# A change to a kernel

A Trainium2 kernel in Tile. Each change is traced through the code before it is run; then its result is given, and at the end why.

## The inputs

From the reference program:

~~~python
D_MODEL = 2048
BATCH = 1
SEQ = 128
DEPTH = 1
DEC_BATCH = 1
DEC_SEQ = 512
PAST_LEN = 128
GRID_W = 64
MIX_W = D_MODEL
GROUP_W = MIX_W // 4
POOL_WINDOWS = (2, 4, 8, 16)
POOL_CH = GROUP_W // len(POOL_WINDOWS)
LRU_W = GROUP_W
LRU_BLOCKS = 8
LRU_BLOCK_W = LRU_W // LRU_BLOCKS
LRU_CONV = 4
LRU_C = 8.0
CM_W = GROUP_W
CM_CONV = 31
NA_HEADS = 8
NA_HEAD_DIM = GROUP_W // NA_HEADS
NA_KH = 8
NA_KW = 16
Q_BLOCK = 128
D_FF = ((8 * D_MODEL // 3 + 255) // 256) * 256
N_MOD = 6
P_POOL = 0
P_LRU_X = P_POOL + GROUP_W
P_LRU_G = P_LRU_X + LRU_W
P_CM = P_LRU_G + LRU_W
P_QKV = P_CM + 2 * CM_W
D_IN = P_QKV + 3 * GROUP_W
EPS = 1e-6
NEG_INF = -1e30
kernel_name = 'hybrid_pool_lru_conv_natten_prefix_step'
~~~

The reference program's inputs, by name, type and shape:

~~~text
x_prompt: float32 [1, 128, 2048]
x_sample: float32 [1, 512, 2048]
cache_k: float32 [1, 1, 128, 8, 64]
cache_v: float32 [1, 1, 128, 8, 64]
state_lru: float32 [1, 1, 2, 512]
c: float32 [1, 2048]
c_ctx: float32 [2048]
w_ada: float32 [1, 2048, 12288]
b_ada: float32 [1, 12288]
g_pre_mix: float32 [1, 2048]
g_post_mix: float32 [1, 2048]
g_pre_ffn: float32 [1, 2048]
g_post_ffn: float32 [1, 2048]
w_in: float32 [1, 2048, 4096]
pool_w: float32 [1, 4, 128, 128]
pool_scale: float32 [1, 512]
lru_conv_w: float32 [1, 4, 512]
lru_conv_b: float32 [1, 512]
lru_gate_w: float32 [1, 2, 2, 8, 64, 64]
lru_gate_b: float32 [1, 2, 2, 512]
lru_lambda: float32 [1, 2, 512]
cm_dw_w: float32 [1, 31, 512]
cm_dw_b: float32 [1, 512]
cm_ln_g: float32 [1, 512]
cm_ln_b: float32 [1, 512]
cm_pw_w: float32 [1, 512, 512]
cm_pw_b: float32 [1, 512]
na_rpb: float32 [1, 8, 15, 31]
w_out: float32 [1, 2048, 2048]
ffn_w1: float32 [1, 2048, 5632]
ffn_w3: float32 [1, 2048, 5632]
ffn_w2: float32 [1, 5632, 2048]
~~~

## The kernel

This version passes the check below. Parts that the changes do not touch are left out, as marked.

~~~python
from contextlib import ExitStack
import concourse.bass as bass
import concourse.tile as tile
from concourse import mybir
from concourse._compat import with_exitstack
F32 = mybir.dt.float32
F32R = mybir.dt.float32r
AF = mybir.ActivationFunctionType
ALU = mybir.AluOpType
AX = mybir.AxisListType
P = 128
D = 2048
TP = 128
TS = 512
T = TP + TS
NT = T // P
KD = D // P
KH = 4
NFF = 44
CF = 4
NC = NFF // CF
XA = 384
EPS = 1e-6
GW = 64
WINDOWS = (2, 4, 8, 16)
SEQS = ((0, TP), (TP, TS))
V_GPM, V_GPF, V_PS, V_LCW, V_LCB, V_LGB, V_LAM, V_H0 = 0, 16, 32, 36, 52, 56, 72, 80
V_DWW, V_DWB, V_LNG, V_LNB, V_PWB, V_BADA = 88, 212, 216, 220, 224, 228
NV = 228 + 96
def f32(ap):
    return ap.bitcast(F32)
class Stream:
    def __init__(self, nc, pools, part_pools):
        self.nc, self.pools, self.part_pools = nc, pools, part_pools
        self.items, self.pieces = [], []
        self.loaded = self.cut = self.at = 0
        self.ahead = 0
        self.out = {k: 0 for k in pools}
        self.part_out = [0] * len(part_pools)
        self.raw, self.parts = {}, {}
    def add(self, src, dims, split, where="raw"):
        j = len(self.items)
        self.items.append((src, dims, split, where))
        self.pieces += [(j, 0), (j, 1)] if split else [(j, None)]
    @staticmethod
    def size(dims):
        n = 1
        for x in dims:
            n *= x
        return n
    def view(self, t, dims):
        v = t[:, 0:self.size(dims)]
        if len(dims) == 2:
            v = v.rearrange("p (a b) -> p a b", a=dims[0])
        if len(dims) == 3:
            v = v.rearrange("p (a b c) -> p a b c", a=dims[0], b=dims[1])
        return v
    def load(self):
        while self.loaded < len(self.items):
            src, dims, split, where = self.items[self.loaded]
            pool, most = self.pools[where]
            if self.out[where] >= most:
                return
            t = pool().tile([P, 1024], F32, tag="raw", name=f"raw{self.loaded}")
            self.nc.sync.dma_start(out=self.view(t, dims), in_=src)
            self.raw[self.loaded] = t
            self.out[where] += 1
            self.loaded += 1
    def cut_ahead(self, upto):
        while self.cut <= upto and self.cut < len(self.pieces):
# ... lines 71 to 74 left out
            if split:
# ... lines 76 to 82 left out
                hi = pool.tile([P, 512], F32R, tag="hi", name=f"hi{self.cut}")
                lo = pool.tile([P, 512], F32R, tag="lo", name=f"lo{self.cut}")
                self.nc.scalar.copy(hi[:, 0:n], t)
                self.nc.vector.tensor_tensor(out=lo[:, 0:n], in0=t, in1=f32(hi[:, 0:n]), op=ALU.subtract)
                self.parts[self.cut] = (hi, lo, i)
                self.part_out[i] += 1
                if half:
                    self.raw.pop(j)
                    self.out[where] -= 1
            self.cut += 1
    def take(self, hold=0):
        i = self.at
        for j in [j for j in self.parts if j < i - hold]:
            self.part_out[self.parts.pop(j)[2]] -= 1
        for j in [j for j in self.raw if not self.items[j][2] and j < self.pieces[i][0]]:
            self.raw.pop(j)
            self.out[self.items[j][3]] -= 1
        self.load()
        self.cut_ahead(i)
        self.load()
        self.cut_ahead(i + self.ahead)
        self.load()
        self.at += 1
        j, half = self.pieces[i]
        src, dims, split, where = self.items[j]
        if split:
            hi, lo, _ = self.parts[i]
            d = (dims[0] // 2,) + tuple(dims[1:])
            return self.view(hi, d), self.view(lo, d)
        return self.view(self.raw[j], dims)
@with_exitstack
def backbone(ctx: ExitStack, tc: tile.TileContext, a, outs):
    nc = tc.nc
    y_all, o_k, o_v, o_st = outs
    pool = lambda name, bufs=1, **kw: ctx.enter_context(tc.tile_pool(name=name, bufs=bufs, **kw))
# ... lines 118 to 122 left out
    resid = rctx.enter_context(tc.tile_pool(name="resid", bufs=1, side="right"))
    ps = pool("ps", 8, space=bass.MemoryType.PSUM)
    dram = pool("dram", 1, space=bass.MemoryType.DRAM)
    def bank(name):
        return ps.tile([P, 512], F32, tag="b", name=name)
    def mm(out, lhsT, rhs, start, stop):
        nc.tensor.matmul(out=out, lhsT=lhsT, rhs=rhs, start=start, stop=stop)
    vec = const.tile([P, NV], F32, name="vec")
    cst = const.tile([P, P + 96], F32, name="cst")
    ident = cst[:, 0:P]
    ones = const.tile([P, 1], F32, name="ones")
    eps = const.tile([P, 1], F32, name="eps")
    cs = const.tile([P, KD, 32], F32, name="cs")
    S1 = const.tile([P, KD, 2], F32, name="S1")
    H1 = const.tile([P, KD, 2], F32, name="H1")
    S2 = const.tile([P, KD, 2], F32, name="S2")
    H2 = const.tile([P, KD, 2], F32, name="H2")
    gm1 = const.tile([P, 512], F32, name="gm1")
    gm2 = const.tile([P, 512], F32, name="gm2")
    lc = const.tile([P, 2, 8], F32, name="lc")
    sm = const.tile([P, 8, 8], F32, name="sm")
    ssq = const.tile([P, NT, 8], F32, name="ssq")
    smallp = pool("smallp")
    mask = cst[:, P:P + 96].rearrange("p (t j) -> p t j", t=3)
    RhG = [resid.tile([P, 4, T], F32R, name=f"RhG{k}") for k in range(KD // 4)]
    RlG = [resid.tile([P, 4, T], F32R, name=f"RlG{k}") for k in range(KD // 4)]
    Rh = [RhG[k // 4][:, k % 4, :] for k in range(KD)]
    Rl = [RlG[k // 4][:, k % 4, :] for k in range(KD)]
    HALF = (slice(0, XA), slice(XA, T))
    pools = {}
    def scope(name, bufs=1, **kw):
        c = ExitStack()
        return c.enter_context(tc.tile_pool(name=name, bufs=bufs, **kw)), c
    def small(name):
        return smallp.tile([P, 1], F32, tag="r", name=name, bufs=12)
    def rsqrt_steps(r, v, t):
        nc.scalar.activation(out=r, in_=v, func=AF.Sqrt)
        nc.vector.reciprocal(out=r, in_=r)
        yield
        nc.vector.tensor_tensor(out=t, in0=v, in1=r, op=ALU.mult)
        nc.vector.tensor_tensor(out=t, in0=t, in1=r, op=ALU.mult)
        yield
        nc.vector.tensor_scalar(out=t, in0=t, scalar1=-0.5, scalar2=1.5, op0=ALU.mult, op1=ALU.add)
        nc.vector.tensor_tensor(out=r, in0=r, in1=t, op=ALU.mult)
    def rsqrt(r, v, t):
        for _ in rsqrt_steps(r, v, t):
            pass
    def token_sum(b, src, first, last):
        for t in range(NT):
            mm(b[:, t:t + 1], src[:, t * P:(t + 1) * P], ones, first, last)
    def spread(v, name):
        bs = [bank(name + "a"), bank(name + "b")]
        for t in range(NT):
            b, c = (bs[0], t) if t < 3 else (bs[1], t - 3)
            mm(b[:, c * P:(c + 1) * P], v[:, t:t + 1].to_broadcast([P, P]), ident, True, True)
        return bs
    ud = dram.tile([32, P, T], F32, name="ud")
    x2d = dram.tile([NT, P, D], F32, name="x2d")
    more = {"n": 0}
    class Count:
        def __init__(self, key):
            self.key = key
        def __gt__(self, n):
            return more[self.key] > n
# ... lines 187 to 189 left out
    ada6 = w_ada.rearrange("(k p) (m c) -> k p m c", p=P, m=6)
    def ada_item(m0, sub, k):
        return (ada6[k, :, m0:m0 + 2, sub * 512:(sub + 1) * 512], (2, 512), False, "ada" if m0 == 0 else "raw")
    def gate_item(m, half, k):
        return (ada6[k, :, m, half * 1024:(half + 1) * 1024], (1024,), False)
    order = []
    for i in range(4):
        order += [("ca", i, 12 + i), ("cg", i, 16 + i)]
    for i in range(4):
        order += [("lx", i, 4 + i), ("lg", i, 8 + i)]
    for i in range(4):
        order += [("q", i, 20 + i), ("k", i, 24 + i), ("v", i, 28 + i)]
    for i in range(4):
        order += [("pl", i, i)]
    KC0 = 4
    TAPS = 3
    N_KEPT = 8
    first_order = [order[n][2] for n in range(31, -1, -1)]
    def step(items, emit):
        for it in items:
            st.add(*it)
        return emit
    def add(pairs):
        return [step(items, emit) for items, emit in pairs]
    def merge(main, side, upto=None):
        upto = upto or len(main)
        out, j = [], 0
        for i, m in enumerate(main):
            out.append(m)
            e = min(len(side), (len(side) * (i + 1) + upto - 1) // upto)
            out += side[j:e]
            j = e
        return out + side[j:]
    fillers = []
    def advance(n=1):
        for _ in range(n):
            for f in list(fillers):
                try:
                    next(f)
                except StopIteration:
                    fillers.remove(f)
    def drain():
        while fillers:
            advance()
    acc_bank = {}
    def ada_steps(m0, sub, dS, dH, vg, then=None):
        def one(k):
            def emit():
                g = st.take()
                if k == 0:
                    acc_bank[m0, sub] = bank(f"ada{m0}_{sub}")
                b = acc_bank[m0, sub]
                for j in range(4):
                    mm(b[32 * j:32 * j + 32, 0:256], cs[:, k, :],
                       g[:, j // 2, 256 * (j % 2):256 * (j % 2) + 256], k == 0, k == KD - 1)
                if k == KD - 1:
                    fillers.append(ada_end(m0, sub, dS, dH, vg, then))
            return [ada_item(m0, sub, k)], emit
        return [one(k) for k in range(KD)]
    def ada_end(m0, sub, dS, dH, vg, then):
        b = acc_bank.pop((m0, sub))
        t = rowp.tile([P, 512], F32, tag="row", name=f"am{m0}_{sub}")
        (nc.vector.tensor_copy if m0 == 0 else nc.scalar.copy)(t[:, 0:256], b[:, 0:256])
        yield
        pt = bank(f"at{m0}_{sub}")
# ... lines 255 to 258 left out
        for m, q0, dst in ((m0, 0, dH), (m0 + 1, 2, dS)):
            bias = vec[:, V_BADA + 16 * m + 4 * sub:V_BADA + 16 * m + 4 * sub + 4].rearrange(
                "p (j b o) -> p j b o", b=2, o=1)
            nc.vector.tensor_tensor(
                out=dst[:, ks, :].rearrange("p (j b) c -> p j b c", b=2),
                in0=pv[:, q0:q0 + 2, :, 0:2], in1=bias.to_broadcast([P, 2, 2, 2]), op=ALU.add)
        nc.vector.tensor_scalar(out=dS[:, ks, :], in0=dS[:, ks, :], scalar1=1.0, scalar2=None, op0=ALU.add)
        nc.vector.tensor_tensor(
            out=dS[:, ks, :], in0=dS[:, ks, :],
            in1=vec[:, vg + 4 * sub:vg + 4 * sub + 4].rearrange("p (k o) -> p k o", o=1).to_broadcast([P, 4, 2]),
            op=ALU.mult)
        if then is not None:
            for k in range(4 * sub, 4 * sub + 4):
                then(k)
                yield
    def gate_steps(m, dst, row):
        def one(k, half):
            def emit():
                if k == 0 and half == 0:
                    acc_bank[m] = bank(f"gate{m}")
                if k == KD - 4 and half == 0:
                    rws = [rowp.tile([P, 512], F32, tag="row", name=f"row{m}_{i}") for i in range(2)]
                    for i in range(2):
                        nc.gpsimd.dma_start(out=rws[i], in_=a["rows"][row, i])
                    acc_bank[m, "rows"] = rws
                b = acc_bank[m]
                g = st.take()
                for j in range(2):
                    q = 2 * half + j
                    mm(b[32 * q:32 * q + 32, :], cs[:, k, :], g[:, 512 * j:512 * j + 512],
                       k == 0, k == KD - 1)
                if k == KD - 1 and half == 1:
                    b = acc_bank.pop(m)
                    rws = acc_bank.pop((m, "rows"))
                    nc.vector.tensor_tensor(out=dst, in0=b, in1=rws[0], op=ALU.add)
                    nc.vector.tensor_tensor(out=dst, in0=dst, in1=rws[1], op=ALU.mult)
            return [gate_item(m, half, k)], emit
        return [one(k, half) for k in range(KD) for half in range(2)]
# ... lines 297 to 299 left out
    def gemm_b(b0, b1, hi, lo, ks, first, last):
        for kk, k in enumerate(ks):
            s0, s1 = first and kk == 0, last and kk == len(ks) - 1
            for w, r, x, y in ((hi, Rh, s0, False), (hi, Rl, False, False), (lo, Rh, False, s1)):
                if b0 is not None:
                    mm(b0[:, 0:XA], w[:, kk, :], r[k][:, 0:XA], x, y)
                if b1 is not None:
                    mm(b1[:, 0:T - XA], w[:, kk, :], r[k][:, XA:T], x, y)
    def sb(name):
        return pools["s"].tile([P, T], F32, tag="s", name=name)
    def part_load(n):
        if n >= N_KEPT and n < 32:
            f = order[n][2]
            t = sb(f"u{f}")
            nc.sync.dma_start(out=t, in_=ud[f])
            parts[f] = t
    def first_step(i):
        fs = first_order[2 * i:2 * i + 2]
        def emit(e):
            hi, lo = st.take()
            f = fs[e]
            b0, b1 = bank(f"w{f}a"), bank(f"w{f}b")
            gemm_b(b0, b1, hi[:, 0], lo[:, 0], range(KC0), True, True)
            t = sb(f"u{f}")
            nc.scalar.copy(t[:, 0:XA], b0[:, 0:XA])
            nc.scalar.copy(t[:, XA:T], b1[:, 0:T - XA])
            if 2 * i + e < 32 - N_KEPT:
                nc.gpsimd.dma_start(out=ud[f], in_=t)
            else:
                parts[f] = t
            advance()
        src = a["w_in"][i * 2:i * 2 + 2, :, 0:KC0, :].rearrange("f p k c -> p f k c")
        def both():
            emit(0)
            emit(1)
        return [(src, (2, KC0, P), True)], both
    def last_step(n):
        kind, i, f = order[n]
        def emit(g):
            if g == 0:
                part_load(n + 1)
                acc_bank["w"] = (bank(f"w{f}a"), bank(f"w{f}b"))
            b0, b1 = acc_bank["w"]
            k0 = KC0 + 6 * g
            hi, lo = st.take()
            gemm_b(b0, b1, hi, lo, range(k0, k0 + 3), g == 0, False)
            advance()
            hi, lo = st.take()
            gemm_b(b0, b1, hi, lo, range(k0 + 3, k0 + 6), False, g == 1)
            if g == 1:
                t = parts.pop(f)
                if kind == "q":
                    o = sb(f"q{i}")
                    nc.vector.tensor_tensor(out=o[:, 0:P], in0=b0[:, 0:P], in1=t[:, 0:P], op=ALU.add)
                    ov = o[:, P:T].rearrange("p (t r c) -> p r t c", t=4, r=8)
                    tv = t[:, P:T].rearrange("p (r t c) -> p r t c", t=4, r=8)
                    nc.vector.tensor_tensor(
                        out=ov[:, 0:4], in0=b0[:, P:XA].rearrange("p (r t c) -> p r t c", t=4, r=4),
                        in1=tv[:, 0:4], op=ALU.add)
                    nc.vector.tensor_tensor(
                        out=ov[:, 4:8], in0=b1[:, 0:T - XA].rearrange("p (r t c) -> p r t c", t=4, r=4),
                        in1=tv[:, 4:8], op=ALU.add)
                    t = o
                else:
                    nc.vector.tensor_tensor(out=t[:, 0:XA], in0=b0[:, 0:XA], in1=t[:, 0:XA], op=ALU.add)
                    nc.vector.tensor_tensor(out=t[:, XA:T], in0=b1[:, 0:T - XA], in1=t[:, XA:T], op=ALU.add)
                    if kind == "cg":
                        nc.scalar.activation(out=t, in_=t, func=AF.Sigmoid)
                u[kind, i] = t
                ready[kind, i] = True
        it = lambda g: [(a["w_in"][31 - n, :, KC0 + 6 * g:KC0 + 6 * g + 6, :], (6, P), True)]
        return [(it(0), lambda: emit(0)), (it(1), lambda: emit(1))]
    def put_y(k, b0, b1, func, bias, scale):
        tmp = sb(f"y{k}")
        for b, s in ((b0, HALF[0]), (b1, HALF[1])):
            n = s.stop - s.start
            kw = {} if bias is None else {"bias": bias}
            nc.scalar.activation(out=Rh[k][:, s], in_=b[:, 0:n], func=func, scale=scale, **kw)
            nc.scalar.activation(out=tmp[:, s], in_=b[:, 0:n], func=func, scale=scale, **kw)
        nc.vector.tensor_tensor(out=Rl[k], in0=tmp, in1=f32(Rh[k]), op=ALU.subtract)
    def put_f32(k, t):
        nc.scalar.copy(Rh[k], t)
        nc.vector.tensor_tensor(out=Rl[k], in0=t, in1=f32(Rh[k]), op=ALU.subtract)
    Y_CM, Y_POOL, Y_ATT, Y_LRU = 0, 4, 8, 12
    row_of = {Y_POOL: 0, Y_LRU: 4, Y_CM: 8, Y_ATT: 12}
    y_att, y_lru = {}, {}
    def attention():
        raws, combs, vtoks, kvps = {}, {}, {}, {}
        def load_raw(hp):
            r_ = sb(f"rpb{hp}")[:, 0:512].rearrange("p (e x) -> p e x", e=2)
            nc.gpsimd.dma_start(out=r_, in_=a["rpb"][:, 2 * hp:2 * hp + 2, :])
            raws[hp] = r_
        def pre(hp):
            r_ = raws.pop(hp)
            comb = pools["x"].tile([P, 3, 512], F32, tag="comb", name=f"comb{hp}")
# ... lines 395 to 413 left out
            vtok = pools["x"].tile([P, 8, P], F32, tag="vtok", name=f"vtok{hp}", bufs=2)
            kvp = pools["x"].tile([P, 2, P], F32, tag="kvp", name=f"kvp{hp}", bufs=2)
# ... lines 416 to 431 left out
        def cols(t):
            return (0, 24) if t == 0 else (16 * t - 8, 24 if t == 3 else 32)
        def score(hp, t):
# ... lines 435 to 447 left out
            prs = [pools["x"].tile([P, 384], F32, tag="pr", name=f"pr{hp}_{t}_{e}", bufs=2) for e in range(2)]
            s4s = [pools["x"].tile([P, 4], F32, tag="s4", name=f"s4{hp}_{t}_{e}", bufs=6) for e in range(2)]
# ... lines 450 to 481 left out
        def turn(hp, t, prs):
            res = []
            for e in range(2):
                pr = prs[e]
                pb = bank(f"pt{hp}_{t}_{e}")
                pt = pools["x"].tile([P, 384], F32, tag="ptt", name=f"ptt{hp}_{t}_{e}", bufs=2)
# ... lines 488 to 550 left out
    def conv():
        for i in range(4):
# ... lines 553 to 559 left out
            side = pools["x"].tile([P, T], F32, tag="side", name=f"side{i}", bufs=2)
# ... lines 561 to 564 left out
            for n, d in enumerate([d for d in range(-15, 16) if d]):
                for s0, m in SEQS:
# ... lines 567 to 571 left out
                    else:
                        t = pools["x"].tile([P, TS], F32, tag="tap", name=f"tap{i}_{n}_{s0}", bufs=4)
# ... lines 574 to 580 left out
    def conformer_end():
        pw = pools["x"].tile([P, 4, 512], F32, tag="pw", name="pw")
# ... lines 583 to 607 left out
        v, rs, t = sb("cv"), sb("crs"), sb("crt")
# ... lines 609 to 617 left out
        for _ in range(2):
# ... lines 619 to 650 left out
        def mix_(g):
            o = outs_.pop(g)
            bs = [bank(f"pl{g}a"), bank(f"pl{g}b")]
            for h, s in enumerate(HALF):
                mm(bs[h][:, 0:s.stop - s.start], pwt[:, g, :], o[:, s], True, True)
            put_y(Y_POOL + g, bs[0], bs[1], AF.Copy, None, vec[:, V_PS + g:V_PS + g + 1])
# ... lines 657 to 666 left out
    def lru():
        x_ = pools["x"]
        xb, hf, gws, ri, ms_ = {}, {}, {}, {}, {}
        def load_gw(d):
            for g in range(2):
                gw = sb(f"gw{d}{g}")[:, 0:512].rearrange("p (i c) -> p i c", i=4)
                nc.gpsimd.dma_start(out=gw, in_=a["gate_w"][:, 8 * d + 4 * g:8 * d + 4 * g + 4, :])
                gws[d, g] = gw
        def gates(d, i):
            for g in range(2):
                idx = (d * 2 + g) * 4 + i
                bs = [bank(f"lg{idx}a"), bank(f"lg{idx}b")]
                for h, s in enumerate(HALF):
                    mm(bs[h][:, 0:s.stop - s.start], gws[d, g][:, i, :], xb[i][:, s], True, True)
                o = x_.tile([P, T], F32, tag="l", name=f"lr{idx}", bufs=8)
                for h, s in enumerate(HALF):
                    nc.scalar.activation(out=o[:, s], in_=bs[h][:, 0:s.stop - s.start], func=AF.Sigmoid,
                                         bias=vec[:, V_LGB + idx:V_LGB + idx + 1])
                ri[i, g] = o
        def decays(d, i):
            c = d * 4 + i
            m_ = sb(f"lm{c}")
            nc.scalar.activation(out=m_, in_=ri[i, 0], func=AF.Tanh, scale=lc[:, 1, c:c + 1])
            nc.scalar.activation(out=ri[i, 0], in_=ri[i, 0], func=AF.Exp, scale=lc[:, 0, c:c + 1])
            nc.gpsimd.tensor_tensor(out=ri[i, 1], in0=ri[i, 1], in1=xb[i], op=ALU.mult)
            if d == 1:
                xb.pop(i)
            ms_[i] = m_
        def scan(d, i):
# ... lines 696 to 699 left out
            for s0, n in SEQS:
                s = slice(s0, s0 + n) if d == 0 else (
                    slice(s0 + n - 1, s0 - 1 if s0 else None, -1))
                init = vec[:, V_H0 + d * 4 + i:V_H0 + d * 4 + i + 1] if s0 else 0.0
                nc.vector.tensor_tensor_scan(out=h[:, s], data0=a_[:, s], data1=m_[:, s], initial=init,
                                             op0=ALU.mult, op1=ALU.add)
            e = TP - 1 if d == 0 else 0
            nc.gpsimd.dma_start(out=o_st[d, i * P:(i + 1) * P].rearrange("(p o) -> p o", o=1), in_=h[:, e:e + 1])
            if d == 0:
                hf[i] = h
            else:
                nc.gpsimd.tensor_tensor(out=hf[i], in0=hf[i], in1=h, op=ALU.add)
                nc.gpsimd.tensor_tensor(out=hf[i], in0=hf[i], in1=u.pop(("lg", i)), op=ALU.mult)
                y_lru[i] = hf.pop(i)
        load_gw(0)
        for i in range(4):
            while not ready.get(("lx", i)):
                yield
            x = u.pop(("lx", i))
            o = sb(f"xb{i}")
            w = vec[:, V_LCW + 4 * i:V_LCW + 4 * i + 4]
# ... lines 721 to 728 left out
            xb[i] = o
            x = None
            yield
            if i:
# ... lines 733 to 736 left out
        for d in range(2):
# ... lines 738 to 742 left out
            for i in range(4):
                nc.scalar.activation(out=ms_[i], in_=ms_[i], func=AF.Sqrt)
            yield
            if d == 0:
                while not ready.get(("lg", 3)):
                    yield
                for i in range(4):
                    nc.scalar.activation(out=u["lg", i], in_=u["lg", i], func=AF.Gelu_apprx_tanh)
                for i in range(4):
                    scan(0, i)
# ... lines 753 to 762 left out
    def mixers():
        pools["x"], c = scope("mixp")
        yield from conv()
        yield from conformer_end()
        c.close()
        pools["x"], c = scope("lrup")
        yield from lru()
        c.close()
        pools["x"], c = scope("attp")
        yield from attention()
        c.close()
# ... lines 774 to 777 left out
    nc.vector.memset(ones, 1.0)
    nc.vector.memset(eps, EPS)
    pools["s"], s_ctx = scope("sp", 24)
    pools["ada"], ada_ctx = scope("adap", 5)
# ... lines 782 to 784 left out
    nc.scalar.activation(out=cs.rearrange("p k (r c) -> p k r c", c=2), in_=ctv.to_broadcast([P, KD, 16, 2]),
                         func=AF.Silu)
    xt = []
    for k in range(KD):
        t = sb(f"xT{k}")
        nc.sync.dma_start(out=t, in_=a["xT"][k])
        xt.append(t)
    def h_low(k):
        nc.vector.tensor_tensor(out=Rl[k], in0=xt[k], in1=f32(Rh[k]), op=ALU.subtract)
        xt[k] = None
    def h_make(k):
        t = xt[k]
        for cond, s in ((0, slice(0, TP)), (1, slice(TP, T))):
            nc.vector.tensor_scalar(out=t[:, s], in0=t[:, s], scalar1=S1[:, k, cond:cond + 1],
                                    scalar2=H1[:, k, cond:cond + 1], op0=ALU.mult, op1=ALU.add)
        nc.scalar.copy(Rh[k], t)
        if k % 4:
            h_low(k - 1)
        if k % 4 == 3:
            h_low(k)
    def norms():
        for k in range(4, KD):
            nc.vector.tensor_tensor(out=xt[k], in0=xt[k], in1=rs1, op=ALU.mult)
            if k % 2:
                yield
    p_ada0 = add(ada_steps(0, 0, S1, H1, V_GPM, h_make))
    ada1 = [x for sub in (1, 2, 3) for x in ada_steps(0, sub, S1, H1, V_GPM, h_make)]
    p_c0 = add(merge([first_step(i) for i in range(16)], ada1, 14))
    rest = gate_steps(2, gm1, 0)
    for sub in range(4):
        rest += ada_steps(3, sub, S2, H2, V_GPF)
    p_c1 = add(merge([x for n in range(32) for x in last_step(n)], rest))
    is_main = [not any(e is y for _, y in rest) for e in p_c1]
    kgroups = []
    for y0 in (Y_CM, Y_LRU, Y_ATT, Y_POOL):
        for h in range(2):
            kgroups.append((y0 + 2 * h, row_of[y0] // 2 + h))
    wbank, mix, gbank = {}, {}, {}
    def wout_step(n, gi, ts):
        y0, kg = kgroups[gi]
        def emit():
            if gi == 0:
                for t in ts:
                    wbank[t] = bank(f"wo{n}_{t}")
            for kk in range(2):
                hi, lo = st.take()
                k = y0 + kk
                s0, s1 = gi == 0 and kk == 0, gi == 7 and kk == 1
                for t in ts:
                    tt = slice(t * P, (t + 1) * P)
                    mm(wbank[t], Rh[k][:, tt], hi[:, 0, :], s0, False)
                    mm(wbank[t], Rh[k][:, tt], lo[:, 0, :], False, False)
                    mm(wbank[t], Rl[k][:, tt], hi[:, 0, :], False, s1)
                    if s1:
                        b = wbank.pop(t)
                        cc = slice(n * 512, n * 512 + 512)
                        if t not in mix:
                            mix[t] = pools["x"].tile([P, D], F32, tag="mix", name=f"mix{t}", bufs=5)
                        nc.vector.tensor_copy(mix[t][:, cc], b)
                        jk = pools["x"].tile([P, 512], F32, tag="jk", name=f"jk{n}_{t}")
                        nc.scalar.activation(out=jk, in_=b, func=AF.Square, accum_out=ssq[:, t, n:n + 1])
                advance(2 if ts == (3, 4) else 1)
        src = w_out[kg * 256:(kg + 1) * 256, n * 512:(n + 1) * 512].rearrange("(k p) c -> p k c", p=P)
        return [(src, (2, 512), True)], emit
    gate2 = gate_steps(5, gm2, 1)
    p_wo = [add([wout_step(0, gi, range(NT)) for gi in range(8)])]
    p_wo.append(add(merge([wout_step(1, gi, range(NT)) for gi in range(8)], gate2[0:8])))
    p_wo.append(add(merge([wout_step(2, gi, range(NT)) for gi in range(8)], gate2[8:16])))
    p_wo.append(add(merge([wout_step(3, gi, (0, 1, 2)) for gi in range(8)], gate2[16:20])))
    p_wo.append(add(merge([wout_step(3, gi, (3, 4)) for gi in range(8)], gate2[20:32])))
    gh, gl, acc, hb, late = {}, {}, {}, {}, []
    def ff1_step(f, which, kh, part="XY"):
        wsrc = w1 if which == 0 else w3
        def emit():
            key = f, which
            if kh == 0:
                b = hb.get(key, [None, None])
                for i, p_ in enumerate("XY"):
                    if p_ in part:
                        b[i] = bank(f"h{which}_{f}{p_}")
                hb[key] = b
            b0, b1 = hb[key]
            for h in range(2):
                hi, lo = st.take()
                k0 = kh * 8 + h * 4
                gemm_b(b0 if "X" in part else None, b1 if "Y" in part else None, hi, lo,
                       range(k0, k0 + 4), k0 == 0, k0 == 12)
                advance(1)
            if kh == 1 and "Y" in part:
                hb.pop(key)
                fp = pools["x"]
                if which == 0:
                    s = fp.tile([P, T], F32, tag="si", name=f"si{f}", bufs=2)
                    nc.scalar.activation(out=s[:, 0:XA], in_=b0[:, 0:XA], func=AF.Silu)
                    nc.scalar.activation(out=s[:, XA:T], in_=b1[:, 0:T - XA], func=AF.Silu)
                    hb["s"] = s
                else:
                    s = hb["s"]
                    nc.vector.tensor_tensor(out=s[:, 0:XA], in0=b0[:, 0:XA], in1=s[:, 0:XA], op=ALU.mult)
                    nc.vector.tensor_tensor(out=s[:, XA:T], in0=b1[:, 0:T - XA], in1=s[:, XA:T], op=ALU.mult)
                    gh[f] = fp.tile([P, T], F32R, tag="gh", name=f"gh{f}", bufs=6)
                    gl[f] = fp.tile([P, T], F32R, tag="gl", name=f"gl{f}", bufs=6)
                    nc.scalar.copy(gh[f], s)
                    nc.vector.tensor_tensor(out=gl[f], in0=s, in1=f32(gh[f]), op=ALU.subtract)
        return [(wsrc[f, :, kh * 8:kh * 8 + 8, :], (8, P), True)], emit
    def ff2_step(c, n, kg):
        r0 = (c * CF + 2 * kg) * P
        cc = slice(n * 512, n * 512 + 512)
        last = c == NC - 1
        by_tile = last and n >= 2
        def evac(t, n):
            b = wbank.pop(t)
            cc = slice(n * 512, n * 512 + 512)
            if c == 0:
                if t not in acc:
                    acc[t] = pools["x"].tile([P, D], F32, tag="acc", name=f"acc{t}", bufs=5)
                nc.scalar.copy(acc[t][:, cc], b)
            else:
                nc.vector.tensor_tensor(out=acc[t][:, cc], in0=b, in1=acc[t][:, cc], op=ALU.add)
            if last:
                jk = pools["x"].tile([P, 512], F32, tag="jk", name=f"jf{n}_{t}")
                nc.scalar.activation(out=jk, in_=acc[t][:, cc], func=AF.Square, accum_out=ssq[:, t, n:n + 1])
                nc.vector.tensor_tensor(out=acc[t][:, cc], in0=acc[t][:, cc], in1=G2[:, 0 if t == 0 else 1, cc],
                                        op=ALU.mult)
                if n == 3:
                    final(t)
        def part(t, kk, hi, lo):
            tt = slice(t * P, (t + 1) * P)
            f = c * CF + kk
            mm(wbank[t], gh[f][:, tt], hi[:, 0, :], kk == 0, False)
            mm(wbank[t], gh[f][:, tt], lo[:, 0, :], False, False)
            mm(wbank[t], gl[f][:, tt], hi[:, 0, :], False, kk == 3)
        def emit():
            for h in range(2):
                kk = 2 * kg + h
                if by_tile:
                    late.append(st.take(hold=len(late)))
                    continue
                hi, lo = st.take()
                for t in range(NT):
                    if kk == 0:
                        wbank[t] = bank(f"f2_{c}_{n}_{t}")
                    part(t, kk, hi, lo)
                    if kk == 3:
                        evac(t, n)
                advance(1)
            if len(late) == 8:
                for t in range(NT):
                    for i in range(8):
                        if i % 4 == 0:
                            wbank[t] = bank(f"f2l_{i}_{t}")
                        part(t, i % 4, *late[i])
                        if i % 4 == 3:
                            evac(t, 2 + i // 4)
        return [(w2[r0:r0 + 256, cc].rearrange("(k p) c -> p k c", p=P), (2, 512), True)], emit
    def final(t):
        rs = rms_scale(t, 4, f"f{t}")
        for n in range(4):
            cc = slice(n * 512, n * 512 + 512)
            if n == 0:
                nc.gpsimd.tensor_scalar(out=acc[t][:, cc], in0=acc[t][:, cc], scalar1=rs, scalar2=None, op0=ALU.mult)
                nc.gpsimd.tensor_tensor(out=acc[t][:, cc], in0=acc[t][:, cc], in1=x2s[t][:, cc], op=ALU.add)
            else:
                nc.vector.scalar_tensor_tensor(out=acc[t][:, cc], in0=acc[t][:, cc], scalar=rs, in1=x2s[t][:, cc],
                                               op0=ALU.mult, op1=ALU.add)
            if n % 2:
                cw = slice((n - 1) * 512, (n + 1) * 512)
                nc.sync.dma_start(out=y_all[t * P:(t + 1) * P, cw], in_=acc[t][:, cw])
    def rms_scale(t, n, name, at=0):
        v, r, w = small("v" + name), small("r" + name), small("w" + name)
        nc.vector.tensor_reduce(out=v, in_=ssq[:, t, at:at + n], axis=AX.X, op=ALU.add)
        nc.vector.tensor_scalar(out=v, in0=v, scalar1=1.0 / D, scalar2=EPS, op0=ALU.mult, op1=ALU.add)
        rsqrt(r, v, w)
        return r
    def gate_bank(gm, cond, n):
        b = bank(f"gb{cond}_{n}")
        mm(b, ident[:, 32 * n + cond:32 * n + cond + 1].to_broadcast([P, P]), gm, True, True)
        return b
    def gate_rows(gm, to):
        for cond in to:
            for n in range(4):
                nc.scalar.copy(to[cond][:, n * 512:(n + 1) * 512], gate_bank(gm, cond, n))
            yield
    XYF = [(0, 0), (0, 1), (1, 0), (1, 1)]
    p_x = add([ff1_step(f, wh, kh, "X") for f, wh in XYF for kh in range(2)])
    p_y = add([ff1_step(f, wh, kh, "Y") for f, wh in XYF for kh in range(2)])
    ff = []
    for c in range(NC + 1):
        g1 = []
        if c < NC:
            for f in range(c * CF, c * CF + CF):
                if f >= 2:
                    g1 += [ff1_step(f, wh, kh) for wh in range(2) for kh in range(2)]
        g2 = [] if c == 0 else [ff2_step(c - 1, n, kg) for n in range(4) for kg in range(2)]
        if c < NC:
            ff.append(add(g1[0:4] + g2 + g1[4:]))
        else:
            ff.append(add(g2))
    def run(lst):
        for e in lst:
            e()
    def decay():
        lam = vec[:, V_LAM:V_LAM + 8]
        z, s_, q_, p_, m_ = (sm[:, i, :] for i in range(5))
        nc.vector.tensor_scalar(out=m_, in0=lam, scalar1=-1.0, scalar2=None, op0=ALU.mult)
        nc.vector.tensor_tensor(out=z, in0=lam, in1=m_, op=ALU.max)
        yield
        nc.scalar.activation(out=z, in_=z, func=AF.Exp, scale=-1.0)
        nc.vector.tensor_scalar(out=s_, in0=z, scalar1=2.0, scalar2=None, op0=ALU.add)
        yield
        nc.vector.reciprocal(out=s_, in_=s_)
# ... lines 996 to 1000 left out
        for n in (13, 11, 9, 7, 5, 3, 1):
            nc.vector.tensor_tensor(out=p_, in0=p_, in1=q_, op=ALU.mult)
            nc.vector.tensor_scalar(out=p_, in0=p_, scalar1=1.0 / n, scalar2=None, op0=ALU.add)
            yield
        nc.vector.tensor_tensor(out=p_, in0=p_, in1=s_, op=ALU.mult)
        nc.vector.tensor_scalar(out=m_, in0=m_, scalar1=0.0, scalar2=None, op0=ALU.max)
        yield
        nc.vector.scalar_tensor_tensor(out=p_, in0=p_, scalar=2.0, in1=m_, op0=ALU.mult, op1=ALU.add)
        nc.vector.tensor_scalar(out=lc[:, 0, :], in0=p_, scalar1=-8.0, scalar2=None, op0=ALU.mult)
        yield
        nc.vector.tensor_scalar(out=lc[:, 1, :], in0=p_, scalar1=4.0, scalar2=0.0, op0=ALU.mult, op1=ALU.max)
# ... lines 1012 to 1015 left out
    for k in range(KD):
        sq = sb(f"sq{k}")
        nc.scalar.activation(out=sq, in_=xt[k], func=AF.Square)
        if k:
            nc.vector.tensor_tensor(out=sq, in0=sq, in1=sq_, op=ALU.add)
        sq_ = sq
    run(p_ada0[:5])
    token_sum(b, sq_, True, True)
    v1, r1, w1_ = (sm[:, 5 + i, 0:NT] for i in range(3))
    nc.vector.tensor_scalar(out=v1, in0=b[:, 0:NT], scalar1=1.0 / D, scalar2=EPS, op0=ALU.mult, op1=ALU.add)
    rsqrt(r1, v1, w1_)
    for h, b in enumerate(spread(r1, "rs1")):
        nc.scalar.copy(rs1[:, HALF[h]], b[:, 0:HALF[h].stop - HALF[h].start])
    for k in range(4):
        nc.vector.tensor_tensor(out=xt[k], in0=xt[k], in1=rs1, op=ALU.mult)
    run(p_ada0[5:])
    advance(3)
    st.cut_ahead(st.at + 1)
    drain()
    st.ahead = 12
    fillers += [norms(), decay()]
    run(p_c0)
    drain()
    ada_ctx.close()
    fillers += [mixers()]
    pool_f = pooling()
    for e, main in zip(p_c1, is_main):
        e()
        if main:
            advance()
            if ready.get(("v", 3)) and pool_f not in fillers and not ready.get("pool"):
                fillers.append(pool_f)
                ready["pool"] = True
    ready["w_in"] = True
    for i in range(4):
        put_f32(Y_LRU + i, y_lru.pop(i))
    run(p_wo[0][0:4])
    drain()
    for i in range(4):
        put_f32(Y_ATT + i, y_att.pop(i))
    s_ctx.close()
    pools["x"], x_ctx = scope("xp")
    pools["part"], part_ctx = scope("partx", 4)
    more["n"] = 4
    run(p_wo[0][4:])
    run(p_wo[1])
    G = pools["x"].tile([P, D], F32, tag="G", name="G")
    fillers.append(gate_rows(gm1, {1: G}))
    run(p_wo[2])
    drain()
    dgs = {}
    def chain_a(t):
        xp = pools["x"]
        rs = rms_scale(t, 4, f"m{t}")
        for n in range(4):
            cc = slice(n * 512, n * 512 + 512)
            x = xp.tile([P, 512], F32, tag="xt", name=f"xm{t}_{n}", bufs=5)
            nc.sync.dma_start(out=x, in_=a["x"][t * P:(t + 1) * P, cc])
            g = G[:, cc] if t else gate_bank(gm1, 0, n)
            nc.vector.scalar_tensor_tensor(out=mix[t][:, cc], in0=mix[t][:, cc], scalar=rs, in1=g,
                                           op0=ALU.mult, op1=ALU.mult)
            e = nc.gpsimd if n % 2 == 0 else nc.vector
            e.tensor_tensor(out=mix[t][:, cc], in0=mix[t][:, cc], in1=x, op=ALU.add)
            if n == 1:
                yield
        nc.gpsimd.dma_start(out=x2d[t], in_=mix[t])
        for n in range(4):
            cc = slice(n * 512, n * 512 + 512)
            jk = xp.tile([P, 512], F32, tag="jk", name=f"jm{n}_{t}")
            nc.scalar.activation(out=jk, in_=mix[t][:, cc], func=AF.Square, accum_out=ssq[:, t, 4 + n:5 + n])
        yield
        r2 = rms_scale(t, 4, f"n{t}", 4)
        dg = xp.tile([P, P], F32, tag="dg", name=f"dg{t}", bufs=2)
        nc.vector.tensor_scalar(out=dg, in0=ident, scalar1=r2, scalar2=None, op0=ALU.mult)
        dgs[t] = dg
        yield
    def chain_b(t):
        cond = 0 if t == 0 else 1
        xp = pools["x"]
        dg = dgs.pop(t)
        tt = slice(t * P, (t + 1) * P)
        for kq in range(4):
            b = bank(f"tp{t}_{kq}")
            for j in range(4):
                k = 4 * kq + j
                mm(b[:, j * P:(j + 1) * P], mix[t][:, k * P:(k + 1) * P], dg, True, True)
            for j in range(4):
                k = 4 * kq + j
                bb = b[:, j * P:(j + 1) * P]
                tmp = xp.tile([P, P], F32, tag="tm", name=f"tm{t}_{k}", bufs=4)
                nc.scalar.activation(out=Rh[k][:, tt], in_=bb, func=AF.Identity, scale=S2[:, k, cond:cond + 1],
                                     bias=H2[:, k, cond:cond + 1])
                nc.vector.tensor_scalar(out=tmp, in0=bb, scalar1=S2[:, k, cond:cond + 1],
                                        scalar2=H2[:, k, cond:cond + 1], op0=ALU.mult, op1=ALU.add)
                nc.vector.tensor_tensor(out=Rl[k][:, tt], in0=tmp, in1=f32(Rh[k][:, tt]), op=ALU.subtract)
            yield
    def chains(ts):
        yield from chain_a(ts[0])
        for i, t in enumerate(ts):
            if i + 1 < len(ts):
                yield from chain_a(ts[i + 1])
            yield from chain_b(t)
    run(p_wo[3])
    fillers.append(chains((0, 1, 2)))
    run(p_wo[4])
    drain()
    fillers.append(chains((3, 4)))
    run(p_x[:-1])
    more["n"] = 0
    run(p_x[-1:])
    drain()
    part_ctx.close()
    x_ctx.close()
    pools["x"], f_ctx = scope("fp")
    run(p_y)
    for c in range(NC):
        run(ff[c])
    rctx.close()
    tailp, t_ctx = scope("tailp", side="right")
    G2 = tailp.tile([P, 2, D], F32, name="G2")
    x2s = []
    for t in range(NT):
        x = tailp.tile([P, D], F32, name=f"x2_{t}")
        nc.gpsimd.dma_start(out=x, in_=x2d[t])
        x2s.append(x)
    fillers.append(gate_rows(gm2, {c: G2[:, c, :] for c in range(2)}))
    pools["part"], part_ctx = scope("partx2", 4, side="right")
    more["n"] = 4
    run(ff[NC])
    more["n"] = 0
    part_ctx.close()
    t_ctx.close()
    f_ctx.close()
    ms.__exit__(None, None, None)
_IN_ORDER = (
    [3, 2, 1, 0] + [x + i for i in range(3, -1, -1) for x in (28, 24, 20)]
    + [x + i for i in range(3, -1, -1) for x in (8, 4)] + [x + i for i in range(3, -1, -1) for x in (16, 12)]
)
_CONST = {}
def _constants():
    import numpy as np
    if not _CONST:
        m = np.full((8, 16, 3, 32), -1e30, np.float32)
        for ty, t in enumerate((0, 1, 3)):
            for cl in range(16):
                s = min(max(16 * t + cl - 8, 0), 48) - (16 * t - 8)
                m[:, cl, ty, s:s + 16] = 0.0
        _CONST["cst"] = np.concatenate([np.eye(128, dtype=np.float32), m.reshape(128, 96)], axis=1)
        inv = np.zeros((4, 640), np.float32)
        for g, w in enumerate(WINDOWS):
# ... lines 1166 to 1171 left out
def _layout(x):
    import numpy as np
    A = {k: np.asarray(v) for k, v in x.items()}
    fm = lambda v, n: np.moveaxis(v.reshape(v.shape[:-1] + (n, 128)), -1, 0).reshape(128, -1)
    o = {}
    xa = np.concatenate([A["x_prompt"][0], A["x_sample"][0]], axis=0)
    o["x"] = xa
    o["xT"] = xa.T.reshape(16, 128, 640)
    o["ct"] = np.stack([A["c_ctx"], A["c"][0]], axis=-1).reshape(16, 128, 2).transpose(1, 0, 2).reshape(128, 32)
    o["w_ada"] = A["w_ada"][0]
    o["w_in"] = A["w_in"][0].reshape(16, 128, 32, 128).transpose(2, 1, 0, 3)[_IN_ORDER]
# ... lines 1183 to 1201 left out
    for i, (m, g) in enumerate(((2, "g_post_mix"), (5, "g_post_ffn"))):
        rows[i, 0] = np.repeat(ba[m * 2048:(m + 1) * 2048].reshape(4, 512), 32, axis=0)
        rows[i, 1] = np.repeat(A[g][0].reshape(4, 512), 32, axis=0)
    o["rows"] = rows
    o["vec"] = np.concatenate([
# ... lines 1207 to 1211 left out
        fm(A["cm_dw_b"][0], 4), fm(A["cm_ln_g"][0], 4), fm(A["cm_ln_b"][0], 4), fm(A["cm_pw_b"][0], 4),
        fm(ba, 96)], axis=1)
    o.update(_constants())
    return o
def kernel(**inputs):
# ... lines 1217 to 1221 left out
    for name, v in _layout(inputs).items():
        v = _np.ascontiguousarray(v)
        arrays[f"in_{name}_dram"] = v
        args[name] = nc.dram_tensor(f"in_{name}_dram", v.shape, mybir.dt.from_np(v.dtype), kind="ExternalInput").ap()
    outs = []
    for i, shape in enumerate(((T, D), (TP, 512), (TP, 512), (2, 512))):
        outs.append(nc.dram_tensor(f"out_{i}_dram", shape, F32, kind="ExternalOutput").ap())
# ... lines 1229 to 1235 left out
~~~

## The check

Each version is built for the chip and then run in the instruction-level simulator with its race detector on. The run must end, and the outputs must be finite and agree with the reference within bounds. A version can fail by a data race, a semaphore race, a deadlock, NaN or inf, wrong values, a read of memory that it has not written, or a refusal by the build. The simulator fills memory that was never written with NaN and refuses most reads of bytes that still belong to an earlier tile. Tile gives a tile its slot at its first write; tiles of one tag take their slots in the order in which the code first writes them, while other ready work may be reordered; a deadlock over slots is found when the kernel is built.

## Change 1, to the kernel above

~~~diff
--- before.py
+++ after.py
@@ -202,7 +202,7 @@
     for i in range(4):
         order += [("pl", i, i)]
     KC0 = 4
-    TAPS = 3
+    TAPS, WAIT = 3, 2
     N_KEPT = 8
     first_order = [order[n][2] for n in range(31, -1, -1)]
     def step(items, emit):
@@ -826,6 +826,9 @@
             if gi == 0:
                 for t in ts:
                     wbank[t] = bank(f"wo{n}_{t}")
+            if gi == 7 and 0 in ts:
+                gbank["G"] = pools["x"].tile([P, 512], F32, tag="g0", name=f"g0_{n}")
+                nc.scalar.copy(gbank["G"], gate_bank(gm1, 0, n))
             for kk in range(2):
                 hi, lo = st.take()
                 k = y0 + kk
@@ -840,19 +843,19 @@
                         cc = slice(n * 512, n * 512 + 512)
                         if t not in mix:
                             mix[t] = pools["x"].tile([P, D], F32, tag="mix", name=f"mix{t}", bufs=5)
-                        nc.vector.tensor_copy(mix[t][:, cc], b)
-                        jk = pools["x"].tile([P, 512], F32, tag="jk", name=f"jk{n}_{t}")
+                        jk = pools["x"].tile([P, 512], F32, tag="tm", name=f"jk{n}_{t}", bufs=3)
                         nc.scalar.activation(out=jk, in_=b, func=AF.Square, accum_out=ssq[:, t, n:n + 1])
-                advance(2 if ts == (3, 4) else 1)
+                        g = gbank.pop("G") if t == 0 else gbank[1][:, cc]
+                        nc.vector.tensor_tensor(out=mix[t][:, cc], in0=b, in1=g, op=ALU.mult)
+                advance()
         src = w_out[kg * 256:(kg + 1) * 256, n * 512:(n + 1) * 512].rearrange("(k p) c -> p k c", p=P)
         return [(src, (2, 512), True)], emit
     gate2 = gate_steps(5, gm2, 1)
     p_wo = [add([wout_step(0, gi, range(NT)) for gi in range(8)])]
-    p_wo.append(add(merge([wout_step(1, gi, range(NT)) for gi in range(8)], gate2[0:8])))
-    p_wo.append(add(merge([wout_step(2, gi, range(NT)) for gi in range(8)], gate2[8:16])))
-    p_wo.append(add(merge([wout_step(3, gi, (0, 1, 2)) for gi in range(8)], gate2[16:20])))
-    p_wo.append(add(merge([wout_step(3, gi, (3, 4)) for gi in range(8)], gate2[20:32])))
-    gh, gl, acc, hb, late = {}, {}, {}, {}, []
+    p_wo.append(add(merge([wout_step(1, gi, range(NT)) for gi in range(8)], gate2[0:12])))
+    for ts, lst in (((0, 1, 2), gate2[12:32]), ((3, 4), [])):
+        p_wo.append(add(merge([wout_step(n, gi, ts) for n in (2, 3) for gi in range(8)], lst)))
+    gh, gl, acc, hb, late, gated = {}, {}, {}, {}, [], {}
     def ff1_step(f, which, kh, part="XY"):
         wsrc = w1 if which == 0 else w3
         def emit():
@@ -904,8 +907,12 @@
             if last:
                 jk = pools["x"].tile([P, 512], F32, tag="jk", name=f"jf{n}_{t}")
                 nc.scalar.activation(out=jk, in_=acc[t][:, cc], func=AF.Square, accum_out=ssq[:, t, n:n + 1])
-                nc.vector.tensor_tensor(out=acc[t][:, cc], in0=acc[t][:, cc], in1=G2[:, 0 if t == 0 else 1, cc],
-                                        op=ALU.mult)
+                g = G2[:, 0 if t == 0 else 1, cc]
+                if n < 2:
+                    (nc.gpsimd if n else nc.vector).tensor_tensor(out=acc[t][:, cc], in0=acc[t][:, cc], in1=g, op=ALU.mult)
+                else:
+                    gated[t, n] = tailp.tile([P, 512], F32, tag="gt", name=f"gt{n}_{t}", bufs=4)
+                    (nc.gpsimd if n == 2 else nc.vector).tensor_tensor(out=gated[t, n], in0=acc[t][:, cc], in1=g, op=ALU.mult)
                 if n == 3:
                     final(t)
         def part(t, kk, hi, lo):
@@ -938,15 +945,21 @@
                             evac(t, 2 + i // 4)
         return [(w2[r0:r0 + 256, cc].rearrange("(k p) c -> p k c", p=P), (2, 512), True)], emit
     def final(t):
-        rs = rms_scale(t, 4, f"f{t}")
-        for n in range(4):
+        e, v, rs, w = small(f"ef{t}"), small(f"vf{t}"), small(f"rf{t}"), small(f"wf{t}")
+        nc.vector.tensor_reduce(out=e, in_=ssq[:, t, 0:3], axis=AX.X, op=ALU.add)
+        nc.vector.tensor_scalar(out=e, in0=e, scalar1=1.0 / D, scalar2=EPS, op0=ALU.mult, op1=ALU.add)
+        nc.vector.tensor_scalar(out=v, in0=ssq[:, t, 3:4], scalar1=1.0 / D, scalar2=e,
+                                op0=ALU.mult, op1=ALU.add)
+        rsqrt(rs, v, w)
+        for n in (2, 3, 0, 1):
             cc = slice(n * 512, n * 512 + 512)
-            if n == 0:
-                nc.gpsimd.tensor_scalar(out=acc[t][:, cc], in0=acc[t][:, cc], scalar1=rs, scalar2=None, op0=ALU.mult)
-                nc.gpsimd.tensor_tensor(out=acc[t][:, cc], in0=acc[t][:, cc], in1=x2s[t][:, cc], op=ALU.add)
+            o = acc[t][:, cc]
+            if n == 0 or (n == 1 and t < NT - 1):
+                nc.scalar.activation(out=o, in_=o, func=AF.Copy, scale=rs)
+                nc.gpsimd.tensor_tensor(out=o, in0=o, in1=x2s[t][:, cc], op=ALU.add)
             else:
-                nc.vector.scalar_tensor_tensor(out=acc[t][:, cc], in0=acc[t][:, cc], scalar=rs, in1=x2s[t][:, cc],
-                                               op0=ALU.mult, op1=ALU.add)
+                nc.vector.scalar_tensor_tensor(out=o, in0=gated.pop((t, n)) if n >= 2 else o, scalar=rs,
+                                               in1=x2s[t][:, cc], op0=ALU.mult, op1=ALU.add)
             if n % 2:
                 cw = slice((n - 1) * 512, (n + 1) * 512)
                 nc.sync.dma_start(out=y_all[t * P:(t + 1) * P, cw], in_=acc[t][:, cw])
@@ -964,7 +977,7 @@
         for cond in to:
             for n in range(4):
                 nc.scalar.copy(to[cond][:, n * 512:(n + 1) * 512], gate_bank(gm, cond, n))
-            yield
+                yield
     XYF = [(0, 0), (0, 1), (1, 0), (1, 1)]
     p_x = add([ff1_step(f, wh, kh, "X") for f, wh in XYF for kh in range(2)])
     p_y = add([ff1_step(f, wh, kh, "Y") for f, wh in XYF for kh in range(2)])
@@ -1057,31 +1070,31 @@
     pools["x"], x_ctx = scope("xp")
     pools["part"], part_ctx = scope("partx", 4)
     more["n"] = 4
+    G = pools["x"].tile([P, D], F32, tag="G", name="G")
+    fillers.append(gate_rows(gm1, {1: G}))
+    gbank[1] = G
     run(p_wo[0][4:])
     run(p_wo[1])
-    G = pools["x"].tile([P, D], F32, tag="G", name="G")
-    fillers.append(gate_rows(gm1, {1: G}))
-    run(p_wo[2])
-    drain()
-    dgs = {}
+    dgs, x_next = {}, {}
+    def x_load(t, n):
+        if t < NT:
+            x = pools["x"].tile([P, 512], F32, tag="xt", name=f"xm{t}_{n}", bufs=4)
+            nc.gpsimd.dma_start(out=x, in_=a["x"][t * P:(t + 1) * P, n * 512:(n + 1) * 512])
+            x_next[t, n] = x
     def chain_a(t):
         xp = pools["x"]
         rs = rms_scale(t, 4, f"m{t}")
         for n in range(4):
             cc = slice(n * 512, n * 512 + 512)
-            x = xp.tile([P, 512], F32, tag="xt", name=f"xm{t}_{n}", bufs=5)
-            nc.sync.dma_start(out=x, in_=a["x"][t * P:(t + 1) * P, cc])
-            g = G[:, cc] if t else gate_bank(gm1, 0, n)
-            nc.vector.scalar_tensor_tensor(out=mix[t][:, cc], in0=mix[t][:, cc], scalar=rs, in1=g,
-                                           op0=ALU.mult, op1=ALU.mult)
-            e = nc.gpsimd if n % 2 == 0 else nc.vector
-            e.tensor_tensor(out=mix[t][:, cc], in0=mix[t][:, cc], in1=x, op=ALU.add)
+            nc.vector.scalar_tensor_tensor(out=mix[t][:, cc], in0=mix[t][:, cc], scalar=rs, in1=x_next.pop((t, n)),
+                                           op0=ALU.mult, op1=ALU.add)
+            x_load(t + 1, n)
             if n == 1:
                 yield
         nc.gpsimd.dma_start(out=x2d[t], in_=mix[t])
         for n in range(4):
             cc = slice(n * 512, n * 512 + 512)
-            jk = xp.tile([P, 512], F32, tag="jk", name=f"jm{n}_{t}")
+            jk = xp.tile([P, 512], F32, tag="tm", name=f"jm{n}_{t}", bufs=3)
             nc.scalar.activation(out=jk, in_=mix[t][:, cc], func=AF.Square, accum_out=ssq[:, t, 4 + n:5 + n])
         yield
         r2 = rms_scale(t, 4, f"n{t}", 4)
@@ -1099,25 +1112,29 @@
             for j in range(4):
                 k = 4 * kq + j
                 mm(b[:, j * P:(j + 1) * P], mix[t][:, k * P:(k + 1) * P], dg, True, True)
+            tm = xp.tile([P, 512], F32, tag="tm", name=f"tm{t}_{kq}", bufs=3).rearrange("p (j c) -> p j c", j=4)
             for j in range(4):
                 k = 4 * kq + j
-                bb = b[:, j * P:(j + 1) * P]
-                tmp = xp.tile([P, P], F32, tag="tm", name=f"tm{t}_{k}", bufs=4)
-                nc.scalar.activation(out=Rh[k][:, tt], in_=bb, func=AF.Identity, scale=S2[:, k, cond:cond + 1],
-                                     bias=H2[:, k, cond:cond + 1])
-                nc.vector.tensor_scalar(out=tmp, in0=bb, scalar1=S2[:, k, cond:cond + 1],
-                                        scalar2=H2[:, k, cond:cond + 1], op0=ALU.mult, op1=ALU.add)
-                nc.vector.tensor_tensor(out=Rl[k][:, tt], in0=tmp, in1=f32(Rh[k][:, tt]), op=ALU.subtract)
+                nc.scalar.activation(out=tm[:, j, :], in_=b[:, j * P:(j + 1) * P], func=AF.Identity,
+                                     scale=S2[:, k, cond:cond + 1], bias=H2[:, k, cond:cond + 1])
+            nc.vector.tensor_copy(RhG[kq][:, :, tt], tm)
+            (nc.gpsimd if kq % 2 else nc.vector).tensor_tensor(
+                out=RlG[kq][:, :, tt], in0=tm, in1=f32(RhG[kq][:, :, tt]), op=ALU.subtract)
             yield
     def chains(ts):
         yield from chain_a(ts[0])
+        for _ in range(WAIT):
+            yield
         for i, t in enumerate(ts):
             if i + 1 < len(ts):
                 yield from chain_a(ts[i + 1])
             yield from chain_b(t)
+    for n in range(4):
+        x_load(0, n)
+    run(p_wo[2])
+    drain()
+    fillers.append(chains((0, 1, 2)))
     run(p_wo[3])
-    fillers.append(chains((0, 1, 2)))
-    run(p_wo[4])
     drain()
     fillers.append(chains((3, 4)))
     run(p_x[:-1])
~~~

### Trace

1. Hunks in order.
- `TAPS, WAIT = 3, 2`: a Python constant, used in `chains`.
- `wout_step` gains a `g0` tile (tag `g0`, pool `xp`) filled from one `gate_bank`. The `jk` tile moves to tag `tm` with 3 buffers. `mix` is now written as `b * g`, and `advance()` is always 1.
- `p_wo` becomes four lists: n=0, n=1 with `gate2[0:12]`, n=2,3 for tiles 0-2 with `gate2[12:32]`, and n=2,3 for tiles 3-4.
- `evac`: products for n>=2 go to `gated` (tag `gt`, `tailp`, 4 buffers); some run on GpSimd.
- `final`: split sum, column order 2, 3, 0, 1, and some scaling on ScalarE.
- `gate_rows`: `yield` moves from once per `cond` to once per `n`.
- The driver creates `G` earlier, x loads go through `x_load` (tag `xt`, 4 buffers), `chain_a` drops the gate factor, and `chain_b` uses a [P,512] `tm`.

2. Stream order against `p_wo`. Items are added as lists 0, 1, 2, 3 and run as `p_wo[0][0:4]`, `p_wo[0][4:]`, `p_wo[1]`, `p_wo[2]`, `p_wo[3]`. `gate2` has 16*2 = 32 steps, and 12 + 20 = 32. The order of `take` matches the order of `add`.

3. Is `G` complete before its first reader? `advance()` sits in the `for kk` body, so there are two per step. `p_wo[0][4:]` starts at gi=4: gi=4 writes G columns n=0,1 and gi=5 writes n=2,3. The first read, `gbank[1][:, cc]`, comes at gi=7, kk=1. All four writes precede it. `gbank["G"]` is set at gi=7 whenever `0 in ts` and popped at t==0 in that same step; the (3,4) list never has t==0.

4. The arithmetic of `mix`. `ssq` still takes the square of the ungated `b`, then `mix = b*g`, then `mix*rs + x`. That equals the old `mix*rs*g + x`. The operands are one PSUM input and one SBUF input on VectorE, which is legal.

5. PSUM banks. In `p_wo[1]`: 5 `wbank`, 1 `gate5`, 1 `gb0_1`, making 7 of 8. In `p_wo[0][4:]`: 5 plus one gate bank. During the chains under `p_wo[3]`: 2 plus 1. Under `p_x`: 4 X banks plus 1. There is room in each.

6. `xt` slots. `x_load(0, 0..3)` fills four. In `chain_a(0)`, n=0 pops (0,0), and its reader is issued before `x_load(1,0)` needs a slot. `chain_a(2)` loads tile 3, which `chains((3, 4))` pops; at t=4, `x_load(5, n)` does nothing. Each slot request follows, in code order, the last use it depends on, so no cycle forms. `tm` tiles are all first written by ScalarE, and their readers are issued before the generator yields, so the same holds there.

7. Space for `xp`: mix 40960, g0 2048, tm 6144, G 8192, xt 8192, dg 1024, together 66560. With `partx` (hi, lo, 4*2048 each = 16384) that is 82944. The attention phase, over the same base, holds sp 61440 + comb 6144 + vtok 8192 + kvp 2048 + pr 3072 + ptt 3072 = 83968 before its small tiles. So `xp` fits.

8. Space for `tailp` on the right: G2 16384, x2 5*8192 = 40960, gt 4*2048 = 8192, partx2 16384; total 81920. The closed `resid` held 8 tiles of 4*640*4 = 10240, also 81920. It fits exactly.

9. `chain_b` columns. `RhG[kq][:, :, tt]` for tiles 0-2 is written while `p_wo[3]` reads only tiles 3 and 4. Both n=2 and n=3 for tiles 0-2 finished in `p_wo[2]`. `p_x` reads columns 0:384 while the chains write 384 upward. The GpSimd subtraction has only SBUF operands. No missing order appears.

10. `final`. e = sum(ssq[0:3])/D + EPS and v = ssq[3]/D + e, the same total. Four small tiles per t are taken from 12. After n=2,3, the store of columns 1024:2048 is issued; after n=0,1, the store of 0:1024. `AF.Copy` with a [P,1] scale appears already in `put_y`'s pooling call. `gated` holds two tiles per t and both are popped in `final(t)`.

11. `gate_rows` in its second use: `fillers.append(gate_rows(gm2, {c: G2[:, c, :] for c in range(2)}))`. Does the slower generator still finish each part of `G2` before a reader? No `drain()` stands between this line and `run(ff[NC])`, so only `advance(1)` in `ff2_step` drives it. The writes, one per call, are: 1-4 for cond 0, n=0..3; 5-8 for cond 1, n=0..3.

12. Running `ff[11]`, i.e. `ff2_step(10, n, kg)` with `last` true:
- n=0, kg=0, h=0 (kk=0): parts, then advance 1 writes G2[:,0,0:512].
- h=1 (kk=1): advance 2 writes G2[:,0,512:1024].
- kg=1, h=0 (kk=2): advance 3 writes G2[:,0,1024:1536].
- h=1 (kk=3): in `for t in range(NT)`, `part` and then `evac(t, n)` run, before advance 4.

`evac(0, 0)` reads G2[:,0,0:512], written at advance 1. `evac(1, 0)` executes `g = G2[:, 0 if t == 0 else 1, cc]`, which is G2[:,1,0:512]. Its only writer is advance 5, which falls at n=1, kk=0. The read is traced before the write, so tracking can only order the later write behind it. Tiles 2, 3 and 4 read the same bytes.

13. Could anything else write or advance earlier? `G2` is created just before, has no memset, and `st.take()` does not touch `fillers`. The old form wrote a whole cond per call, so cond 1 was done at advance 2, ahead of kk=3. Now it is not. The bytes lie in the region freed by `rctx.close()`, where the resid tiles were.

14. The later groups, for completeness. At n=1, kk=3, seven advances are done, and G2[:,1,512:1024] (advance 6) is present. For n=2,3 the late pass runs after eight advances, with all of `G2` written. Only n=0, tiles 1 to 4, is hit.

15. Weighing. Steps 2-10 leave no fault. Steps 11-13 give a read that precedes the only write of its bytes in code order, on every schedule. Wrong values or NaN could only follow from that read, and the simulator should meet the read itself first. The forecast is a failure by reading `G2[:, 1, 0:512]` while it is unwritten in this tile and holds only what the earlier tiles left.

Verdict before the run: it reads memory that it has not written, or goes out of bounds (chance of passing: 3 in 100).

### Result

The version read memory that it had not written, or went out of bounds.

~~~text
RuntimeError: Attempt to read data for sbuf tensor G2_24204 (id: 2918) accessed memory that's potentially conflicting with
  - RhG2_94 (line 147, id: 22)
~~~

## Trying a fix

Steps 11 to 13 found this fault: `evac(1, 0)` reads `G2[:, 1, 0:512]` after three advances, but `gate_rows` writes it at the fifth. `G2_24204` is that tile, and `RhG2_94` is `RhG[2]`, the earlier tile in those bytes. Each call must fill both conditions.

~~~diff
--- before.py
+++ after.py
@@ -975,8 +975,8 @@
         return b
     def gate_rows(gm, to):
-        for cond in to:
-            for n in range(4):
+        for n in range(4):
+            for cond in to:
                 nc.scalar.copy(to[cond][:, n * 512:(n + 1) * 512], gate_bank(gm, cond, n))
-                yield
+            yield
     XYF = [(0, 0), (0, 1), (1, 0), (1, 1)]
     p_x = add([ff1_step(f, wh, kh, "X") for f, wh in XYF for kh in range(2)])
~~~

Call n now writes column group n for every condition. The n=0 readers follow three advances and the n=1 readers seven, so both conditions are present; the late pass follows all eight. G keeps its four calls. Two gate banks beside five `wbank` banks make seven of eight. No new tile is added. What remains is a second fault in the tail that the first one hid, in `gated` or `final`; their counts and sums hold. Chance of passing: 92 in 100.

The patched version passed the check.

The pass confirms that this order cures the fault: the first advance writes `G2[:, 0, 0:512]` and `G2[:, 1, 0:512]`. It was not run on a chip. The change keeps one block per call for `G`, but `G2` now gets two. "Each call must fill both conditions" is too strong: a `drain()` before `run(ff[NC])` would also put every write ahead of the reads, untested here. No other place needs mending.

## Why change 1 failed

Tile's tracking orders a read behind writes already traced and cannot supply one that is traced later. That rule comes from the order of the Python code, and the run agrees with it. In the passing kernel a call wrote a whole cond, so cond 1 was complete at advance 2, ahead of the first `evac`.

On a chip, not run, the product for tiles 1 to 4 would take stale residual bytes and give silently wrong outputs.

The trace in hindsight. The forecast was right, and by the real cause. Step 12 decided it by counting advances; step 11 had posed the question and step 13 excluded other writers. Step 14's seven advances before n=1, kk=3 also hold. The failure came in the simulator, so the build had already accepted the space and slots of steps 5 to 8. The patched version carries the unchanged `final`, `chain_b` and `G` code, and its pass shows no second fault behind the first.

To carry over. When a `yield` moves inside a generator that is stepped by other code with no drain before the reader, count the steps before each first read and list exactly which slices those steps have written, for every index the reader uses.
